# A change to a kernel

A Trainium2 kernel in Tile for eight cores. Each change is traced through the code before it is run; then its result is given, and at the end why.

## The inputs

From the reference program:

~~~python
D_MODEL = 2048
BATCH = 1
SEQ = 256
DEPTH = 1
HEAD_DIM = 128
A_HEADS = 4
A_WIDTH = A_HEADS * HEAD_DIM
A_BLOCK = 256
A_TOPK = 3
A_QCHUNK = 32
RPE_BUCKETS = 32
RPE_MAX_DIST = 128
B_HEADS = 4
B_DK = 128
B_DV = 256
B_KWIDTH = B_HEADS * B_DK
B_VWIDTH = B_HEADS * B_DV
B_LOWRANK = 16
B_GATE_NORM = 16.0
B_CHUNK = 64
C_GROUPS = 4
C_GROUP_DIM = 128
C_WIDTH = C_GROUPS * C_GROUP_DIM
C_CHUNK = 128
N_BRANCH = 3
D_FF = 4 * D_MODEL
EPS = 1e-6
NEG_INF = -1e30
IN_WIDTHS = (A_WIDTH, A_WIDTH, A_WIDTH, B_KWIDTH, B_KWIDTH, B_VWIDTH, B_VWIDTH, B_LOWRANK, C_WIDTH, C_WIDTH, D_MODEL, D_MODEL, D_MODEL)
IN_WIDTH = sum(IN_WIDTHS)
kernel_name = "hybrid_moba_gla_gmlp_block"
_first_inputs = setup_float32
_narrow_inputs = setup_float32
~~~

The reference program's inputs, by name, type and shape, before any split over the cores:

~~~text
x: bfloat16 [1, 256, 2048]
rpe_table: bfloat16 [32, 4]
norm1_g: bfloat16 [1, 2048]
w_in: bfloat16 [1, 2048, 11792]
q_norm_g: bfloat16 [1, 128]
k_norm_g: bfloat16 [1, 128]
gla_lr_w: bfloat16 [1, 16, 512]
gla_lr_b: bfloat16 [1, 512]
gla_out_g: bfloat16 [1, 256]
sg_ln_g: bfloat16 [1, 512]
sg_ln_b: bfloat16 [1, 512]
sg_w: bfloat16 [1, 4, 128, 128]
sg_b: bfloat16 [1, 4, 128]
w_br_a: bfloat16 [1, 512, 2048]
w_br_b: bfloat16 [1, 1024, 2048]
w_br_c: bfloat16 [1, 512, 2048]
w_o: bfloat16 [1, 2048, 2048]
norm2_g: bfloat16 [1, 2048]
w_ff1: bfloat16 [1, 2048, 8192]
w_ff2: bfloat16 [1, 8192, 2048]
~~~

## The kernel

This version passes the check below. Parts that the changes do not touch are left out, as marked.

~~~python
import contextlib
import math
import numpy as np
import concourse.bass as bass
from concourse import mybir
BF = mybir.dt.bfloat16
F32 = mybir.dt.float32
ACT = mybir.ActivationFunctionType
OP = mybir.AluOpType
AX = mybir.AxisListType
EPS = 1e-6
NEG = -1e30
GROUP = [list(range(8))]
C8 = ("core_a", "core_b", "hbm")
def input_shard_spec():
    return {
        "w_br_a": (None, None, C8),
        "w_br_b": (None, None, C8),
        "w_br_c": (None, None, C8),
        "w_o": (None, None, C8),
        "norm2_g": (None, C8),
        "w_ff1": (None, None, C8),
        "w_ff2": (None, None, C8),
    }
# ... lines 25 to 32 left out
    basis = np.zeros((33, 512), np.float32)
    valid = dist >= 0
    basis[bucket[valid], j[valid]] = 1.0
    basis[32, ~valid] = NEG
    return basis
def kernel(tc, ins, outs):
# ... lines 39 to 42 left out
    scr = nc.dram_tensor("bias_scr", [2, 128, 512], BF)
    DEP = mybir.DependencyInfo(mybir.DependencyClass.Sync, mybir.DependencyReason.DATA)
    chain = []
    holds = []
    def load(dst, src, depth=4):
        d = nc.sync.dma_start(out=dst, in_=src)
        for w in holds:
            tc.add_manual_dep(d.ins, w, DEP, reason="load behind exchange")
        holds.clear()
        if len(chain) >= depth:
            tc.add_manual_dep(d.ins, chain[-depth], DEP, reason="bounded loads in flight")
        chain.append(d.ins.name)
    with contextlib.ExitStack() as st:
        st.enter_context(tc.manual_schedule(engines={mybir.EngineType.SP, mybir.EngineType.PE, mybir.EngineType.Activation, mybir.EngineType.DVE}))
        K = st.enter_context(tc.sbuf_pool(name="keep", bufs=1))
        PG = st.enter_context(tc.psum_pool(name="pg", bufs=2))
        PT = st.enter_context(tc.psum_pool(name="pt", bufs=2))
        PM = st.enter_context(tc.psum_pool(name="pm", bufs=4))
        def mmt(w=512):
            return PM.tile([128, 512], F32, name="mm")
        def gt_():
            return PG.tile([128, 512], F32, name="gg")
        def trt():
            return PT.tile([128, 8, 128], BF, name="tr")
        wbr = K.tile([128, 16, 256], BF, name="wbr")
        wo = K.tile([128, 16, 256], BF, name="wo")
        w1 = K.tile([128, 16, 1024], BF, name="w1")
        w2 = K.tile([128, 64, 256], BF, name="w2")
        gth = K.tile([128, 6, 256], BF, name="gth")
        ypay = K.tile([128, 512], BF, name="ypay")
        yall = K.tile([128, 8, 512], BF, name="yall")
        mpay = K.tile([128, 512], BF, name="mpay")
        mall = [K.tile([128, 8, 256], BF, name=f"mall{j}") for j in range(2)]
        hpay = K.tile([128, 512], BF, name="hpay")
        hall = [K.tile([128, 8, 256], BF, name=f"hall{j}") for j in range(2)]
        xo = K.tile([128, 2, 256], BF, name="xo")
        xoT = K.tile([128, 2, 256], F32, name="xoT")
        g2 = K.tile([128, 2], F32, name="g2")
        g2h = K.tile([128, 2], F32, name="g2h")
        hrow = K.tile([128, 2, 256], F32, name="hrow")
        ssq = K.tile([128, 2], F32, name="ssq")
        w1v = ins["w_ff1"][0].rearrange("(k p) c -> p k c", p=128)
        w2v = ins["w_ff2"][0].rearrange("(r q m p) c -> p r q m c", p=128, q=4, m=2)
        w2s = w2[:].rearrange("p (r q m) c -> p r q m c", q=4, m=2)
        def load_w1(q):
            for b in range(4):
                load(w1[:, 4 * b:4 * b + 4, q * 256:(q + 1) * 256], w1v[:, 4 * b:4 * b + 4, q * 256:(q + 1) * 256])
        def load_w2(q):
            for b in range(4):
                rr = slice(4 * (b // 2), 4 * (b // 2) + 4)
                load(w2s[:, rr, q, b % 2], w2v[:, rr, q, b % 2])
        ident = K.tile([128, 128], BF, name="ident")
        g2b = K.tile([128, 2], BF, name="g2b")
        identf = K.tile([128, 128], F32, name="identf")
        g1r = K.tile([16, 128], BF, name="g1r")
        tab4 = K.tile([33, 4], BF, name="tab4")
        basis = wo[0:33, 0:2, :].rearrange("p a b -> p (a b)")
        x = w1[:, 0:4, :].rearrange("p (t a) b -> p t (a b)", t=2)
        xv = ins["x"][0].rearrange("(t p) d -> p t d", p=128)
        for c in range(4):
            load(x[:, :, c * 512:(c + 1) * 512], xv[:, :, c * 512:(c + 1) * 512])
            if c == 0:
                nc.sync.dma_start(out=g1r[:], in_=ins["norm1_g"][0, :].rearrange("(k p) -> k p", p=128))
        nc.scalar.dma_start(out=tab4[0:32, :], in_=ins["rpe_table"][:, :])
        warm = K.tile([128, 512], BF, name="warm")
        nc.vector.memset(warm[:], 0.0)
        pid = nc.partition_id()
        mhalf = K.tile([128, 2], F32, name="mhalf")
        nc.vector.memset(mhalf[:], -0.5)
        def rsq(ap):
            nc.gpsimd.tensor_tensor(out=ap, in0=ap, in1=mhalf[:, 0:ap.shape[1]], op=OP.pow)
        ones = K.tile([128, 128], F32, name="ones")
        nc.gpsimd.memset(ones[:], 1.0)
        nc.gpsimd.affine_select(out=identf[:], in_=ones[:], pattern=[[-1, 128]], compare_op=OP.is_equal, fill=0.0, base=0, channel_multiplier=1)
        nc.vector.tensor_copy(ident[:], identf[:])
        nc.gpsimd.dma_start(out=basis, in_=c_basis[:, :])
        nc.vector.memset(tab4[32:33, :], 1.0)
        with tc.collective(replica_groups=GROUP, shared_outs=[yall[:]] + [m[:] for m in mall] + [m[:] for m in hall], sems=5) as cc:
            def post(E, gate_full, gate_half):
# ... lines 122 to 124 left out
                def ya(i, t):
                    return yall[:, 1 + 4 * (i // 2), (i % 2) * 256 + t * 128:(i % 2) * 256 + t * 128 + 128]
                def yb_(i, t):
                    return yall[:, 2 * (i // 2), (i % 2) * 256 + t * 128:(i % 2) * 256 + t * 128 + 128]
                def yc(g, t):
                    return yall[:, 3 + 4 * t, g * 128:(g + 1) * 128]
                with tc.sbuf_pool(name="mid", bufs=1) as M:
                    def merge(t):
                        acc = None
                        for gi, src, base, n in ((0, ya, 0, 4), (2, yc, 12, 4), (1, yb_, 4, 8)):
# ... lines 135 to 138 left out
                            m = M.tile([128, 256], F32, name=f"m{gi}", bufs=2)
                            nc.vector.scalar_tensor_tensor(out=m[:], in0=gth[:, gi * 2 + t, :], scalar=1.0, in1=ps[:, 0:256], op0=OP.add, op1=OP.mult)
                            if acc is not None:
                                dst = mpay[:, t * 256:(t + 1) * 256] if gi == 1 else m[:]
                                last = nc.vector.tensor_tensor(out=dst, in0=acc[:], in1=m[:], op=OP.add)
                            acc = m
                        inc = cc.remote_dma_broadcast_einops(mall[t][:], mpay[:, t * 256:(t + 1) * 256], remote_sem=cc.sems[1 + t], repeat="R p f -> S p R f")
                        cc.wait_inc(cc.sems[1 + t], inc, acquire=[mall[t][:]])
                        return last
                    def project(t):
                        ps = mmt()
                        for j in range(2):
                            for k in range(16):
                                nc.tensor.matmul(ps[:, j * 128:(j + 1) * 128], lhsT=wo[:, k, j * 128:(j + 1) * 128], rhs=mall[t][:, k // 2, (k % 2) * 128:(k % 2) * 128 + 128], start=(k == 0), stop=(k == 15))
                        for j in range(2):
                            last = nc.vector.scalar_tensor_tensor(out=hpay[:, t * 256 + j * 128:t * 256 + (j + 1) * 128], in0=ps[:, j * 128:(j + 1) * 128], scalar=g2h[:, j:j + 1], in1=xoT[:, j, t * 128:(t + 1) * 128], op0=OP.mult, op1=OP.add)
                        inc = cc.remote_dma_broadcast_einops(hall[t][:], hpay[:, t * 256:(t + 1) * 256], remote_sem=cc.sems[3 + t], repeat="R p f -> S p R f")
                        cc.wait_inc(cc.sems[3 + t], inc, acquire=[hall[t][:]])
                        return last
                    def rows(t):
                        ps = mmt()
                        for k in range(16):
                            nc.tensor.matmul(ps[:, 0:256], lhsT=mall[t][:, k // 2, (k % 2) * 128:(k % 2) * 128 + 128], rhs=wo[:, k, :], start=(k == 0), stop=(k == 15))
                        nc.vector.scalar_tensor_tensor(out=hrow[:, t, :], in0=ps[:, 0:256], scalar=0.5, in1=xo[:, t, :], op0=OP.mult, op1=OP.add)
                        hj = M.tile([128, 256], F32, name="hj")
                        nc.scalar.activation(out=hj[:], in_=hrow[:, t, :], func=ACT.Square, accum_out=ssq[:, t:t + 1])
                    for _ in gate_full(2, 1):
                        pass
# ... lines 167 to 172 left out
                    for i in range(2):
                        for j in range(2):
                            nc.tensor.transpose(pt[:, j * 2 + i, :], xo[:, i, j * 128:(j + 1) * 128], ident[:])
                    for j in range(2):
                        nc.vector.tensor_scalar(out=xoT[:, j, :], in0=pt[:, j * 2:j * 2 + 2, :].rearrange("p a b -> p (a b)"), scalar1=g2[:, j:j + 1], scalar2=None, op0=OP.mult)
# ... lines 178 to 182 left out
                    project(0)
                    rows(0)
                    h1 = project(1)
                    rows(1)
                    holds.append(h1.ins.name)
                    load_w1(3)
            with tc.sbuf_pool(name="early", bufs=1) as E:
                xT = E.tile([128, 16, 256], BF, name="xT")
                wbuf = E.tile([128, 16, 1024], BF, name="wbuf")
                wg = E.tile([128, 3, 16, 256], BF, name="wg")
                rstd = E.tile([128, 2], F32, name="rstd")
                rbc = E.tile([128, 256], F32, name="rbc")
                ss4 = E.tile([128, 2, 2], F32, name="ss4")
                rb = E.tile([128, 2, 128], F32, name="rb")
                g1T = E.tile([128, 16], F32, name="g1T")
                def front(tables, heat):
                    nc.scalar.preload_act_table_set(tables)
                    wps = mmt()
                    for _ in range(heat):
                        nc.tensor.matmul(wps[:], lhsT=warm[:, 0:128], rhs=warm[:], start=True, stop=True)
                    gp = trt()
                    nc.tensor.transpose(gp[:, 0, 0:16], g1r[:], ident[0:16, 0:16])
                    nc.vector.tensor_copy(g1T[:], gp[:, 0, 0:16])
                    def sq(h, i):
                        nc.scalar.activation(out=w2[:, 60:64, :].rearrange("p a b -> p (a b)"), in_=x[:, i, h * 1024:(h + 1) * 1024], func=ACT.Square, accum_out=ss4[:, i, h:h + 1])
                    for c in range(8):
                        if c % 2 == 0:
                            ps = trt()[:, 0:4, :]
                        else:
                            ps = PG.tile([128, 8, 128], BF, name="gg")[:, 0:4, :]
                        for kk in range(2):
                            for i in range(2):
                                nc.tensor.transpose(ps[:, kk * 2 + i, :], x[:, i, (2 * c + kk) * 128:(2 * c + kk + 1) * 128], ident[:])
                        for _ in range(2):
                            nc.tensor.matmul(wps[:, 0:128], lhsT=warm[:, 0:128], rhs=warm[:, 0:128], start=True, stop=True)
                        if c in (3, 6):
                            for kk in range(2):
                                nc.scalar.activation(out=xT[:, 2 * c + kk, :], in_=ps[:, 2 * kk:2 * kk + 2, :].rearrange("p a b -> p (a b)"), func=ACT.Copy, scale=g1T[:, 2 * c + kk:2 * c + kk + 1])
                        else:
                            nc.vector.tensor_tensor(out=xT[:, 2 * c:2 * c + 2, :], in0=ps.rearrange("p (k i) t -> p k (i t)", i=2), in1=g1T[:, 2 * c:2 * c + 2].rearrange("p (k o) -> p k o", o=1).to_broadcast([128, 2, 256]), op=OP.mult)
                        if c in (0, 4):
                            sq(0, c // 4)
                    sq(1, 0)
                    sq(1, 1)
                    nc.vector.tensor_tensor(out=rstd[:], in0=ss4[:, :, 0], in1=ss4[:, :, 1], op=OP.add)
                    nc.vector.tensor_scalar(out=rstd[:], in0=rstd[:], scalar1=1.0 / 2048, scalar2=EPS, op0=OP.mult, op1=OP.add)
                    rsq(rstd[:])
                    nc.vector.tensor_copy(rb[:], rstd[:].rearrange("p (i o) -> p i o", o=1).to_broadcast([128, 2, 128]))
                def make_rbc():
                    psr = mmt()
                    for i in range(2):
                        nc.tensor.matmul(psr[:, i * 128:(i + 1) * 128], lhsT=rb[:, i, :], rhs=identf[:], start=True, stop=True)
                    nc.vector.tensor_copy(rbc[:], psr[:, 0:256])
                def load_gates():
                    for gi in (0, 2, 1):
                        off = 5648 + 2048 * gi
                        for b in range(4):
                            load(wg[:, gi, 4 * b:4 * b + 4], w_in[:, 4 * b:4 * b + 4, bass.ds(pid * 256 + off, 256)], 4 if gi == 0 else 3)
                    load_wbr()
                    nc.sync.dma_start(out=xo[:], in_=xv[:, :, bass.ds(pid * 256, 256)])
                    nc.sync.dma_start(out=g2b[:], in_=ins["norm2_g"][0, :].rearrange("(j p) -> p j", p=128))
                def gate_full(gi, j):
                    ps = gt_()
                    for k in range(16):
                        nc.tensor.matmul(ps[:, 0:256], lhsT=wg[:, gi, k, j * 128:(j + 1) * 128], rhs=xT[:, k, :], start=(k == 0), stop=(k == 15))
                        if k < 15:
                            yield
                    gl = E.tile([128, 256], F32, name="gl", bufs=2)
                    nc.vector.tensor_tensor(out=gl[:], in0=ps[:, 0:256], in1=rbc[:], op=OP.mult)
                    nc.scalar.activation(out=gth[:, gi * 2:gi * 2 + 2, j * 128:(j + 1) * 128], in_=gl[:].rearrange("p (t c) -> p t c", t=2), func=ACT.Tanh, scale=0.5)
                    yield
                def gate_half(gi, t):
                    ps = gt_()
                    ts = slice(t * 128, (t + 1) * 128)
                    for j in range(2):
                        for k in range(16):
                            nc.tensor.matmul(ps[:, j * 128:(j + 1) * 128], lhsT=wg[:, gi, k, j * 128:(j + 1) * 128], rhs=xT[:, k, ts], start=(k == 0), stop=(k == 15))
                    gl = E.tile([128, 256], F32, name="gl", bufs=2)
                    nc.vector.tensor_tensor(out=gl[:].rearrange("p (j t) -> p j t", j=2), in0=ps[:, 0:256].rearrange("p (j t) -> p j t", j=2), in1=rbc[:, ts].rearrange("p (o t) -> p o t", o=1).to_broadcast([128, 2, 128]), op=OP.mult)
                    nc.scalar.activation(out=gth[:, gi * 2 + t, :], in_=gl[:], func=ACT.Tanh, scale=0.5)
                def gate_seq():
                    for gi, j in ((0, 0), (0, 1), (2, 0)):
                        yield from gate_full(gi, j)
                def send_y():
                    inc = cc.remote_dma_broadcast_einops(yall[:], ypay[:], remote_sem=cc.sems[0], repeat="R p f -> S p R f")
                    cc.wait_inc(cc.sems[0], inc, acquire=[yall[:]])
                fill = []
                def pump(n=10 ** 6):
                    for _ in range(n):
                        if next(fill[0], 1) == 1:
                            break
                def start_gates():
                    fill[:] = [gate_seq()]
                def load_wbr():
                    for n, base, cnt in (("w_br_a", 0, 4), ("w_br_c", 12, 4), ("w_br_b", 4, 8)):
                        for b in range(cnt // 4):
                            load(wbr[:, base + 4 * b:base + 4 * b + 4], ins[n][0].rearrange("(k p) c -> p k c", p=128)[:, 4 * b:4 * b + 4])
                def arm_b(A):
# ... lines 281 to 284 left out
                    lrw = A.tile([16, 128], BF, name="lrw")
                    lrb16 = A.tile([128, 1], BF, name="lrb16")
                    ong = A.tile([128, 256], BF, name="ong")
                    for w, off, n in ((wv, 2560, 256), (wk, 2048, 128), (wq, 1536, 128), (wr, 3584, 256)):
                        for b in range(4):
                            if off == 2560:
                                nc.sync.dma_start(out=wbuf[:, 4 * b:4 * b + 4, 256:272], in_=w_in[:, 4 * b:4 * b + 4, 4608:4624])
                            load(w[:, 4 * b:4 * b + 4, :], w_in[:, 4 * b:4 * b + 4, bass.ds(h * n + off, n)])
                        if n == 256 and off == 2560:
                            nc.sync.dma_start(out=lrw[:], in_=ins["gla_lr_w"][0][:, bass.ds(h * 128, 128)])
                            nc.sync.dma_start(out=lrb16[:], in_=ins["gla_lr_b"][0, bass.ds(h * 128, 128)].rearrange("(p o) -> p o", o=1))
                            nc.sync.dma_start(out=ong[:], in_=ins["gla_out_g"][0:1, :].to_broadcast([128, 256]))
                    load_gates()
                    front("natural_log_exp_and_others", 0)
                    gm = A.tile([128, 2, 64], F32, name="gm")
                    nc.gpsimd.affine_select(out=gm[:].rearrange("p a b -> p (a b)"), in_=ones[:], pattern=[[1, 128]], compare_op=OP.is_ge, fill=0.0, base=0, channel_multiplier=-1)
                    nc.gpsimd.affine_select(out=gm[:, 1, :], in_=gm[:, 1, :], pattern=[[0, 64]], compare_op=OP.is_ge, fill=0.0, base=-64, channel_multiplier=1)
                    gmi = A.tile([128, 128], mybir.dt.uint32, name="gmi")
                    nc.gpsimd.tensor_copy(gmi[:], gm[:].rearrange("p a b -> p (a b)"))
                    rmask = A.tile([128, 4, 64], F32, name="rmask")
                    nc.gpsimd.memset(rmask[:], 1.0)
                    nc.gpsimd.memset(rmask[:, :, 0:1], 0.0)
                    qz = A.tile([128, 3, 128], BF, name="qz")
                    nc.gpsimd.memset(qz[:], 0.0)
                    a_sb = A.tile([128, 2, 128], BF, name="a_sb")
                    nc.gpsimd.memset(a_sb[:], 0.0)
                    lrb = A.tile([128, 1], F32, name="lrb")
                    hr = A.tile([128, 2], F32, name="hr")
# ... lines 313 to 316 left out
                    lrs = A.tile([128, 2, 16], BF, name="lrs")
                    v = A.tile([128, 2, 256], BF, name="v")
# ... lines 319 to 321 left out
                    def k_mm(k0, k1):
                        for k in range(k0, k1):
                            nc.tensor.matmul(pk[:, 0:256], lhsT=wk[:, k, :], rhs=xT[:, k, :], start=(k == 0), stop=(k == 15))
# ... lines 325 to 327 left out
                    lrT = A.tile([16, 2, 128], BF, name="lrT")
# ... lines 329 to 336 left out
                    az = A.tile([128, 256], F32, name="az")
                    mz = A.tile([128, 256], F32, name="mz")
# ... lines 339 to 343 left out
                    bc = A.tile([128, 256], F32, name="bc")
                    nc.vector.tensor_tensor_scan(out=bc[:], data0=rmask[:].rearrange("p a b -> p (a b)"), data1=mz[:], initial=0.0, op0=OP.mult, op1=OP.add)
                    ep = A.tile([128, 256], F32, name="ep")
                    en = A.tile([128, 256], F32, name="en")
                    ed = A.tile([128, 256], F32, name="ed")
                    epr = A.tile([128, 256], F32, name="epr")
# ... lines 350 to 355 left out
                    kinv = A.tile([128, 256], BF, name="kinv")
                    kend = A.tile([128, 256], BF, name="kend")
                    qd = A.tile([128, 256], BF, name="qd")
# ... lines 359 to 371 left out
                    rs = A.tile([128, 2, 256], F32, name="rs")
                    rl = A.tile([128, 2, 256], F32, name="rl")
                    nc.vector.tensor_scalar(out=hr[:], in0=rstd[:], scalar1=0.5, scalar2=None, op0=OP.mult)
                    def r_mm(i, k0, k1):
                        for k in range(k0, k1):
                            nc.tensor.matmul(pr[i][:, 0:256], lhsT=xT[:, k, i * 128:(i + 1) * 128], rhs=wr[:, k, :], start=(k == 0), stop=(k == 15))
                    def r_ev(i):
                        nc.scalar.activation(out=rs[:, i, :], in_=pr[i][:, 0:256], func=ACT.Tanh, scale=hr[:, i:i + 1])
                        nc.vector.scalar_tensor_tensor(out=rl[:, i, :], in0=pr[i][:, 0:256], scalar=hr[:, i:i + 1], in1=ong[:], op0=OP.mult, op1=OP.mult)
                        nc.vector.scalar_tensor_tensor(out=rs[:, i, :], in0=rs[:, i, :], scalar=1.0, in1=rl[:, i, :], op0=OP.add, op1=OP.mult)
# ... lines 382 to 384 left out
                    kes = A.tile([128, 2, 128], BF, name="kes")
# ... lines 386 to 393 left out
                    S = [A.tile([128, 256], BF, name=f"S{c}") for c in range(3)]
# ... lines 395 to 405 left out
                    oss = A.tile([128, 2], F32, name="oss")
                    yb = A.tile([128, 2, 256], BF, name="yb")
# ... lines 408 to 421 left out
                    def y_ev(i):
                        r_ev(i)
                        nc.vector.scalar_tensor_tensor(out=yb[:, i, :], in0=po[i][:, 0:256], scalar=oss[:, i:i + 1], in1=rs[:, i, :], op0=OP.mult, op1=OP.mult)
# ... lines 425 to 437 left out
                def arm_a(A):
                    chain.clear()
                    a = pid // 4
                    wq, wk, wv = wbuf[:, :, 0:256], wbuf[:, :, 256:512], wbuf[:, :, 512:768]
                    qg16 = A.tile([128, 2], BF, name="qg16")
                    for w, off in ((wq, 0), (wk, 512), (wv, 1024)):
                        for b in range(4):
                            load(w[:, 4 * b:4 * b + 4, :], w_in[:, 4 * b:4 * b + 4, bass.ds(a * 256 + off, 256)])
                        if off == 0:
                            nc.sync.dma_start(out=qg16[:, 0:1], in_=ins["q_norm_g"][0, :].rearrange("(p o) -> p o", o=1))
                            nc.sync.dma_start(out=qg16[:, 1:2], in_=ins["k_norm_g"][0, :].rearrange("(p o) -> p o", o=1))
                    load_gates()
                    front("exp_and_others", 3)
                    def rows(w, mid=None):
                        ps = [mmt() for _ in range(2)]
                        for k in range(16):
                            if k == 12 and mid is not None:
                                mid()
                            for i in range(2):
                                nc.tensor.matmul(ps[i][:, 0:256], lhsT=xT[:, k, i * 128:(i + 1) * 128], rhs=w[:, k, :], start=(k == 0), stop=(k == 15))
                        return ps
                    pq = rows(wq)
                    tabb = A.tile([33, 2, 128], BF, name="tabb")
                    nc.vector.tensor_copy(tabb[:], tab4[:, bass.ds(a * 2, 2)].rearrange("p (h o) -> p h o", o=1).to_broadcast([33, 2, 128]))
                    rrs = A.tile([128, 2, 512], BF, name="rrs")
                    for hh in range(2):
                        pb = gt_()
                        nc.tensor.matmul(pb[:], lhsT=tabb[:, hh, :], rhs=basis, start=True, stop=True)
                        nc.scalar.copy(rrs[:, hh, :], pb[:])
                    nc.scalar.dma_start(out=scr[:, :, :].rearrange("h p j -> p h j"), in_=rrs[:])
                    bias = A.tile([128, 2, 2, 256], BF, name="bias")
                    qkg = A.tile([128, 1], F32, name="qkg")
                    qgf = A.tile([128, 2], F32, name="qgf")
                    nc.vector.tensor_copy(qgf[:], qg16[:])
                    nc.vector.tensor_scalar(out=qkg[:], in0=qgf[:, 0:1], scalar1=qgf[:, 1:2], scalar2=128 ** -0.5, op0=OP.mult, op1=OP.mult)
                    r2 = A.tile([128, 2, 2], F32, name="r2")
                    r1 = A.tile([128, 2, 2], F32, name="r1")
                    r3 = rstd[:].rearrange("p (i o) -> p i o", o=1).to_broadcast([128, 2, 2])
                    nc.vector.tensor_copy(r1[:], r3)
                    nc.vector.scalar_tensor_tensor(out=r2[:], in0=r1[:], scalar=1.0 / 128, in1=r1[:], op0=OP.mult, op1=OP.mult)
                    qkT = A.tile([128, 2, 2, 256], BF, name="qkT")
                    qs = A.tile([128, 2, 2, 2], F32, name="qs")
                    mh4 = A.tile([128, 4], F32, name="mh4")
                    nc.gpsimd.memset(mh4[:], -0.5)
                    def norm(qi, pq):
                        s3 = qs[:, qi]
                        s4 = s3.rearrange("p i h -> p (i h)")
                        for i in range(2):
                            for hh in range(2):
                                qj = A.tile([128, 128], F32, name="qj", bufs=2)
                                nc.scalar.activation(out=qj[:], in_=pq[i][:, hh * 128:hh * 128 + 128], func=ACT.Square, accum_out=qs[:, qi, i, hh:hh + 1])
                        nc.vector.tensor_tensor(out=s3, in0=s3, in1=r2[:], op=OP.mult)
                        nc.vector.tensor_scalar(out=s4, in0=s4, scalar1=EPS, scalar2=None, op0=OP.add)
                        nc.gpsimd.tensor_tensor(out=s4, in0=s4, in1=mh4[:], op=OP.pow)
                        nc.vector.tensor_tensor(out=s3, in0=s3, in1=r1[:], op=OP.mult)
                        qn = A.tile([128, 2, 2, 128], BF, name="qn", bufs=2)
                        for i in range(2):
                            nc.vector.tensor_tensor(out=qn[:, i], in0=pq[i][:, 0:256].rearrange("p (h d) -> p h d", h=2), in1=qs[:, qi, i, :].rearrange("p (h o) -> p h o", o=1).to_broadcast([128, 2, 128]), op=OP.mult)
                        return qn
                    def flip(qi, qn):
                        pt = trt()
                        for hh in range(2):
                            for i in range(2):
                                nc.tensor.transpose(pt[:, hh * 2 + i, :], qn[:, i, hh, :], ident[:])
                        src = pt[:, 0:4, :].rearrange("p (h i) t -> p h (i t)", h=2)
                        if qi == 0:
                            nc.vector.tensor_scalar(out=qkT[:, 0], in0=src, scalar1=qkg[:], scalar2=None, op0=OP.mult)
                        else:
                            nc.scalar.copy(qkT[:, 1], src)
                    qn = norm(0, pq)
                    for i in range(2):
                        n = 128 * (i + 1)
                        nc.scalar.dma_start(out=bias[:, i, :, 0:n], in_=bass.AP(tensor=scr, offset=255 - 128 * i, ap=[[511, 128], [128 * 512, 2], [1, n]]))
                    pk = rows(wk, lambda: flip(0, qn))
                    kn = norm(1, pk)
                    v = A.tile([128, 2, 256], BF, name="va")
                    pv = rows(wv, lambda: flip(1, kn))
                    for i in range(2):
                        nc.scalar.activation(out=v[:, i, :], in_=pv[i][:, 0:256], func=ACT.Copy, scale=rstd[:, i:i + 1])
                    make_rbc()
                    start_gates()
                    pump(4)
                    pT = A.tile([128, 2, 3, 128], BF, name="pT")
                    units = [(hh, i) for hh in range(2) for i in range(2)]
                    ps_ = {}
                    def score(u):
                        hh, i = units[u]
                        n = 128 * (i + 1)
                        pc = mmt()
                        nc.tensor.matmul(pc[:, 0:n], lhsT=qkT[:, 0, hh, i * 128:(i + 1) * 128], rhs=qkT[:, 1, hh, 0:n], start=True, stop=True)
                        ps_[u] = (pc, n, i, hh, A.tile([128, 256], F32, name="sc", bufs=2), A.tile([128, 2], F32, name="mx", bufs=4), A.tile([128, 256], BF, name="p", bufs=4))
                    def expo(u):
                        pc, n, i, hh, sc, mx, p = ps_[u]
                        nc.vector.tensor_tensor(out=sc[:, 0:n], in0=pc[:, 0:n], in1=bias[:, i, hh, 0:n], op=OP.add)
                        nc.vector.tensor_reduce(out=mx[:, 0:1], in_=sc[:, 0:n], axis=AX.X, op=OP.max, negate=True)
                        nc.scalar.activation(out=p[:, 0:n], in_=sc[:, 0:n], func=ACT.Exp, bias=mx[:, 0:1], accum_out=mx[:, 1:2])
                    def soft(u):
                        pc, n, i, hh, sc, mx, p = ps_[u]
                        nc.vector.reciprocal(out=mx[:, 1:2], in_=mx[:, 1:2])
                        nc.vector.tensor_scalar(out=p[:, 0:n], in0=p[:, 0:n], scalar1=mx[:, 1:2], scalar2=None, op0=OP.mult)
                    def flip_p(u):
                        pc, n, i, hh, sc, mx, p = ps_[u]
                        pt = trt()
                        for b in range(i + 1):
                            nc.tensor.transpose(pt[:, b, :], p[:, b * 128:(b + 1) * 128], ident[:])
                        nc.scalar.copy(pT[:, hh, i:2 * i + 1, :], pt[:, 0:i + 1, :])
                    def outp(hh):
                        py = mmt()
                        vs = slice(hh * 128, hh * 128 + 128)
                        nc.tensor.matmul(py[:, 0:128], lhsT=v[:, 0, vs], rhs=pT[:, hh, 0, :], start=True, stop=True)
                        nc.tensor.matmul(py[:, 128:256], lhsT=v[:, 0, vs], rhs=pT[:, hh, 1, :], start=True, stop=False)
                        nc.tensor.matmul(py[:, 128:256], lhsT=v[:, 1, vs], rhs=pT[:, hh, 2, :], start=False, stop=True)
                        nc.vector.tensor_copy(ypay[:, hh * 256:(hh + 1) * 256], py[:, 0:256])
                    for u in range(4):
                        score(u)
                    expo(0)
                    expo(1)
                    soft(0)
                    pump(10)
                    flip_p(0)
                    expo(2)
                    soft(1)
                    pump(5)
                    flip_p(1)
                    expo(3)
                    soft(2)
                    pump(5)
                    flip_p(2)
                    outp(0)
                    soft(3)
                    pump(4)
                    flip_p(3)
                    pump(2)
                    outp(1)
                    send_y()
                    pump()
                def arm_c(A):
                    chain.clear()
                    half = pid // 4
                    wv, wu = wbuf[:, :, 0:512], wbuf[:, :, 512:1024]
                    lng = A.tile([128, 512], BF, name="lng")
                    lnb = A.tile([128, 512], BF, name="lnb")
                    sgb = A.tile([128, 512], BF, name="sgb")
                    sgw = A.tile([128, 4, 128], BF, name="sgw")
                    for w, off in ((wv, 5136), (wu, 4624)):
                        for b in range(8):
                            load(w[:, 2 * b:2 * b + 2], w_in[:, 2 * b:2 * b + 2, off:off + 512])
                        if off == 5136:
                            nc.sync.dma_start(out=sgw[:], in_=ins["sg_w"][0].rearrange("g t s -> t g s"))
                            nc.sync.dma_start(out=lng[:], in_=ins["sg_ln_g"][0:1, :].to_broadcast([128, 512]))
                            nc.sync.dma_start(out=lnb[:], in_=ins["sg_ln_b"][0:1, :].to_broadcast([128, 512]))
                            nc.sync.dma_start(out=sgb[:], in_=ins["sg_b"].rearrange("o g t -> o (g t)").to_broadcast([128, 512]))
                    load_gates()
                    front("gelu_apprx_tanh_and_others", 0)
                    xc = A.tile([128, 16, 128], BF, name="xc")
                    for b in range(4):
                        nc.vector.tensor_copy(xc[:, 4 * b:4 * b + 4], xT[:, 4 * b:4 * b + 4, bass.ds(half * 128, 128)])
                    rc = A.tile([128, 1], F32, name="rc")
                    nc.vector.tensor_copy(rc[:], rstd[:, bass.ds(half, 1)])
                    cm = A.tile([128, 128], F32, name="cm")
                    nc.gpsimd.affine_select(out=cm[:], in_=ones[:], pattern=[[1, 128]], compare_op=OP.is_ge, fill=0.0, base=0, channel_multiplier=-1)
                    cmi = A.tile([128, 128], mybir.dt.uint16, name="cmi")
                    nc.gpsimd.tensor_copy(cmi[:], cm[:])
                    wT = A.tile([128, 4, 128], BF, name="wT")
# ... lines 602 to 606 left out
                    rbcc = A.tile([128, 128], F32, name="rbcc")
# ... lines 608 to 613 left out
                    gv = A.tile([128, 512], F32, name="gv")
                    mu = A.tile([128, 4], F32, name="mu")
                    nc.scalar.activation(out=gv[:], in_=pv[:], func=ACT.Gelu_apprx_tanh, scale=rc[:], accum_out=mu[:, 0:1])
                    nc.vector.tensor_scalar(out=mu[:, 1:2], in0=mu[:, 0:1], scalar1=-1.0 / 512, scalar2=None, op0=OP.mult)
                    gj = A.tile([128, 512], F32, name="gj")
# ... lines 619 to 623 left out
                    vl = A.tile([128, 512], BF, name="vl")
# ... lines 625 to 632 left out
                    ul = A.tile([128, 4, 128], F32, name="ul")
                    nc.vector.tensor_tensor(out=ul[:], in0=pu[:].rearrange("p (g t) -> p g t", g=4), in1=rbcc[:].rearrange("p (o t) -> p o t", o=1).to_broadcast([128, 4, 128]), op=OP.mult)
                    nc.scalar.activation(out=ul[:], in_=ul[:], func=ACT.Gelu_apprx_tanh)
                    mx = A.tile([128, 512], F32, name="mxc")
# ... lines 637 to 641 left out
                with tc.If(pid % 2 == 1) as odd:
                    with tc.If(pid % 4 == 1) as isa:
                        with tc.sbuf_pool(name="arma", bufs=1, reuse_waits="tile") as A:
                            arm_a(A)
                    with isa.Else():
                        with tc.sbuf_pool(name="armc", bufs=1, reuse_waits="tile") as A:
                            arm_c(A)
                with odd.Else():
                    with tc.sbuf_pool(name="armb", bufs=1, reuse_waits="tile") as A:
                        arm_b(A)
                post(E, gate_full, gate_half)
        with tc.sbuf_pool(name="late", bufs=1) as L:
            NP = 4
            apay = [L.tile([128, 516 if q == 0 else 512], BF, name=f"ap{q}") for q in range(NP)]
            aall = [L.tile([128, 8, 516 if q == 0 else 512], BF, name=f"aa{q}") for q in range(NP)]
            fpay = L.tile([128, 2, 256], BF, name="fpay")
            fall = [L.tile([128, 8, 256], BF, name=f"fall{i}") for i in range(2)]
            tot = L.tile([128, 2], F32, name="tot")
            with tc.collective(replica_groups=GROUP, shared_outs=[a[:] for a in aall] + [f[:] for f in fall], sems=NP + 2) as cc:
                nc.vector.tensor_copy(apay[0][:, 512:514], ssq[:])
                nc.vector.tensor_tensor(out=apay[0][:, 514:516], in0=ssq[:], in1=apay[0][:, 512:514], op=OP.subtract)
                def ffn1(q):
                    hh, t = q // 2, q % 2
                    for b in range(2):
                        ps = mmt()
                        for mm in range(2):
                            m = hh * 4 + b * 2 + mm
                            for k in range(16):
                                nc.tensor.matmul(ps[:, mm * 128:(mm + 1) * 128], lhsT=w1[:, k, m * 128:(m + 1) * 128], rhs=hall[t][:, k // 2, (k % 2) * 128:(k % 2) * 128 + 128], start=(k == 0), stop=(k == 15))
                        rl = L.tile([128, 256], F32, name="rl", bufs=2)
                        nc.scalar.activation(out=rl[:], in_=ps[:, 0:256], func=ACT.Relu)
                        last = nc.vector.tensor_tensor(out=apay[q][:, b * 256:(b + 1) * 256], in0=rl[:], in1=rl[:], op=OP.mult)
                    inc = cc.remote_dma_broadcast_einops(aall[q][:], apay[q][:], remote_sem=cc.sems[q], repeat="R p f -> S p R f")
                    cc.wait_inc(cc.sems[q], inc, acquire=[aall[q][:]])
                    return last
                for q in range(NP):
                    last = ffn1(q)
                    if q == NP - 1:
                        holds.append(last.ins.name)
                    load_w2(q)
                tot4 = L.tile([128, 4], F32, name="tot4")
                nc.vector.tensor_reduce(out=tot4[:], in_=aall[0][:, :, 512:516].rearrange("p r t -> p t r"), axis=AX.X, op=OP.add)
                nc.vector.tensor_tensor(out=tot[:], in0=tot4[:, 0:2], in1=tot4[:, 2:4], op=OP.add)
                nc.vector.tensor_scalar(out=tot[:], in0=tot[:], scalar1=1.0 / 2048, scalar2=EPS, op0=OP.mult, op1=OP.add)
                nc.vector.reciprocal(out=tot[:], in_=tot[:])
                pf = [gt_() for _ in range(2)]
                ov = out.rearrange("(t p) (r c) -> t p r c", p=128, r=8)
                for q in range(NP):
                    hh, t = q // 2, q % 2
                    for mm in range(4):
                        for r in range(8):
                            nc.tensor.matmul(pf[t][:, 0:256], lhsT=aall[q][:, r, mm * 128:(mm + 1) * 128], rhs=w2[:, r * 8 + hh * 4 + mm, :], start=(hh == 0 and r == 0 and mm == 0), stop=(hh == 1 and r == 7 and mm == 3))
                    if hh == 0:
                        continue
                    nc.vector.scalar_tensor_tensor(out=fpay[:, t, :], in0=pf[t][:, 0:256], scalar=tot[:, t:t + 1], in1=hrow[:, t, :], op0=OP.mult, op1=OP.add)
                    inc = cc.remote_dma_broadcast_einops(fall[t][:], fpay[:, t, :], remote_sem=cc.sems[NP + t], repeat="R p f -> S p R f")
                    cc.wait_inc(cc.sems[NP + t], inc, acquire=[fall[t][:]])
                    nc.sync.dma_start(out=ov[t], in_=fall[t][:])
~~~

## The check

Each version is built for the chip and then run in the instruction-level simulator with its race detector on. The run must end, and the outputs must be finite and agree with the reference within bounds. A version can fail by a data race, a semaphore race, a deadlock, NaN or inf, wrong values, a read of memory that it has not written, or a refusal by the build. The simulator fills memory that was never written with NaN and refuses most reads of bytes that still belong to an earlier tile. Tile gives a tile its slot at its first write; tiles of one tag take their slots in the order in which the code first writes them, while other ready work may be reordered; a deadlock over slots is found when the kernel is built. The race detector takes semaphore waits and drains, with what follows from them, as order. Queue order serves between TensorE's matmuls and transposes, except in the row-tile case below; on another engine it does not order a compute instruction's write after an earlier compute instruction's read, whatever the distance. It also counts as data races, when nothing orders them, two engines on one PSUM bank and 32-partition quadrant, reads included; two matmuls from different row tiles of one tiling mode into one bank and quadrant; and two Pool instructions in which different Q7 cores both read or both write the same 16 partitions, the cores being counted from each operand's start partition. A wait on an engine's compute instruction covers its earlier compute instructions. Most reads of SBUF or PSUM bytes last written under another tensor's name are refused, padding included.

## Change 1, to the kernel above

~~~diff
--- before.py
+++ after.py
@@ -93,6 +93,7 @@
                 load(w2s[:, rr, q, b % 2], w2v[:, rr, q, b % 2])
         ident = K.tile([128, 128], BF, name="ident")
         g2b = K.tile([128, 2], BF, name="g2b")
+        uT = K.tile([128, 256], F32, name="uT")
         identf = K.tile([128, 128], F32, name="identf")
         g1r = K.tile([16, 128], BF, name="g1r")
         tab4 = K.tile([33, 4], BF, name="tab4")
@@ -150,6 +151,8 @@
                         for j in range(2):
                             for k in range(16):
                                 nc.tensor.matmul(ps[:, j * 128:(j + 1) * 128], lhsT=wo[:, k, j * 128:(j + 1) * 128], rhs=mall[t][:, k // 2, (k % 2) * 128:(k % 2) * 128 + 128], start=(k == 0), stop=(k == 15))
+                        if t == 1:
+                            nc.scalar.activation(out=uT[:], in_=ps[:, 0:256], func=ACT.Copy, scale=0.5)
                         for j in range(2):
                             last = nc.vector.scalar_tensor_tensor(out=hpay[:, t * 256 + j * 128:t * 256 + (j + 1) * 128], in0=ps[:, j * 128:(j + 1) * 128], scalar=g2h[:, j:j + 1], in1=xoT[:, j, t * 128:(t + 1) * 128], op0=OP.mult, op1=OP.add)
                         inc = cc.remote_dma_broadcast_einops(hall[t][:], hpay[:, t * 256:(t + 1) * 256], remote_sem=cc.sems[3 + t], repeat="R p f -> S p R f")
@@ -183,7 +186,6 @@
                     project(0)
                     rows(0)
                     h1 = project(1)
-                    rows(1)
                     holds.append(h1.ins.name)
                     load_w1(3)
             with tc.sbuf_pool(name="early", bufs=1) as E:
@@ -213,7 +215,7 @@
                         for kk in range(2):
                             for i in range(2):
                                 nc.tensor.transpose(ps[:, kk * 2 + i, :], x[:, i, (2 * c + kk) * 128:(2 * c + kk + 1) * 128], ident[:])
-                        for _ in range(2):
+                        for _ in range(1):
                             nc.tensor.matmul(wps[:, 0:128], lhsT=warm[:, 0:128], rhs=warm[:, 0:128], start=True, stop=True)
                         if c in (3, 6):
                             for kk in range(2):
@@ -224,6 +226,7 @@
                             sq(0, c // 4)
                     sq(1, 0)
                     sq(1, 1)
+                def finish_rstd():
                     nc.vector.tensor_tensor(out=rstd[:], in0=ss4[:, :, 0], in1=ss4[:, :, 1], op=OP.add)
                     nc.vector.tensor_scalar(out=rstd[:], in0=rstd[:], scalar1=1.0 / 2048, scalar2=EPS, op0=OP.mult, op1=OP.add)
                     rsq(rstd[:])
@@ -296,6 +299,7 @@
                             nc.sync.dma_start(out=ong[:], in_=ins["gla_out_g"][0:1, :].to_broadcast([128, 256]))
                     load_gates()
                     front("natural_log_exp_and_others", 0)
+                    finish_rstd()
                     gm = A.tile([128, 2, 64], F32, name="gm")
                     nc.gpsimd.affine_select(out=gm[:].rearrange("p a b -> p (a b)"), in_=ones[:], pattern=[[1, 128]], compare_op=OP.is_ge, fill=0.0, base=0, channel_multiplier=-1)
                     nc.gpsimd.affine_select(out=gm[:, 1, :], in_=gm[:, 1, :], pattern=[[0, 64]], compare_op=OP.is_ge, fill=0.0, base=-64, channel_multiplier=1)
@@ -447,7 +451,10 @@
                             nc.sync.dma_start(out=qg16[:, 0:1], in_=ins["q_norm_g"][0, :].rearrange("(p o) -> p o", o=1))
                             nc.sync.dma_start(out=qg16[:, 1:2], in_=ins["k_norm_g"][0, :].rearrange("(p o) -> p o", o=1))
                     load_gates()
+                    tabb = A.tile([33, 2, 128], BF, name="tabb")
+                    nc.vector.tensor_copy(tabb[:], tab4[:, bass.ds(a * 2, 2)].rearrange("p (h o) -> p h o", o=1).to_broadcast([33, 2, 128]))
                     front("exp_and_others", 3)
+                    finish_rstd()
                     def rows(w, mid=None):
                         ps = [mmt() for _ in range(2)]
                         for k in range(16):
@@ -457,14 +464,6 @@
                                 nc.tensor.matmul(ps[i][:, 0:256], lhsT=xT[:, k, i * 128:(i + 1) * 128], rhs=w[:, k, :], start=(k == 0), stop=(k == 15))
                         return ps
                     pq = rows(wq)
-                    tabb = A.tile([33, 2, 128], BF, name="tabb")
-                    nc.vector.tensor_copy(tabb[:], tab4[:, bass.ds(a * 2, 2)].rearrange("p (h o) -> p h o", o=1).to_broadcast([33, 2, 128]))
-                    rrs = A.tile([128, 2, 512], BF, name="rrs")
-                    for hh in range(2):
-                        pb = gt_()
-                        nc.tensor.matmul(pb[:], lhsT=tabb[:, hh, :], rhs=basis, start=True, stop=True)
-                        nc.scalar.copy(rrs[:, hh, :], pb[:])
-                    nc.scalar.dma_start(out=scr[:, :, :].rearrange("h p j -> p h j"), in_=rrs[:])
                     bias = A.tile([128, 2, 2, 256], BF, name="bias")
                     qkg = A.tile([128, 1], F32, name="qkg")
                     qgf = A.tile([128, 2], F32, name="qgf")
@@ -505,11 +504,17 @@
                         else:
                             nc.scalar.copy(qkT[:, 1], src)
                     qn = norm(0, pq)
+                    rrs = A.tile([128, 2, 512], BF, name="rrs")
+                    for hh in range(2):
+                        pb = gt_()
+                        nc.tensor.matmul(pb[:], lhsT=tabb[:, hh, :], rhs=basis, start=True, stop=True)
+                        nc.scalar.copy(rrs[:, hh, :], pb[:])
+                    nc.scalar.dma_start(out=scr[:, :, :].rearrange("h p j -> p h j"), in_=rrs[:])
+                    pk = rows(wk, lambda: flip(0, qn))
+                    kn = norm(1, pk)
                     for i in range(2):
                         n = 128 * (i + 1)
                         nc.scalar.dma_start(out=bias[:, i, :, 0:n], in_=bass.AP(tensor=scr, offset=255 - 128 * i, ap=[[511, 128], [128 * 512, 2], [1, n]]))
-                    pk = rows(wk, lambda: flip(0, qn))
-                    kn = norm(1, pk)
                     v = A.tile([128, 2, 256], BF, name="va")
                     pv = rows(wv, lambda: flip(1, kn))
                     for i in range(2):
@@ -525,7 +530,7 @@
                         n = 128 * (i + 1)
                         pc = mmt()
                         nc.tensor.matmul(pc[:, 0:n], lhsT=qkT[:, 0, hh, i * 128:(i + 1) * 128], rhs=qkT[:, 1, hh, 0:n], start=True, stop=True)
-                        ps_[u] = (pc, n, i, hh, A.tile([128, 256], F32, name="sc", bufs=2), A.tile([128, 2], F32, name="mx", bufs=4), A.tile([128, 256], BF, name="p", bufs=4))
+                        ps_[u] = (pc, n, i, hh, A.tile([128, 256], F32, name="sc", bufs=4), A.tile([128, 2], F32, name="mx", bufs=4), A.tile([128, 256], BF, name="p", bufs=4))
                     def expo(u):
                         pc, n, i, hh, sc, mx, p = ps_[u]
                         nc.vector.tensor_tensor(out=sc[:, 0:n], in0=pc[:, 0:n], in1=bias[:, i, hh, 0:n], op=OP.add)
@@ -550,22 +555,16 @@
                         nc.vector.tensor_copy(ypay[:, hh * 256:(hh + 1) * 256], py[:, 0:256])
                     for u in range(4):
                         score(u)
-                    expo(0)
-                    expo(1)
-                    soft(0)
-                    pump(10)
+                        expo(u)
+                    for u in range(4):
+                        soft(u)
+                    pump(26)
                     flip_p(0)
-                    expo(2)
-                    soft(1)
-                    pump(5)
                     flip_p(1)
-                    expo(3)
-                    soft(2)
-                    pump(5)
+                    pump(3)
                     flip_p(2)
                     outp(0)
-                    soft(3)
-                    pump(4)
+                    pump(2)
                     flip_p(3)
                     pump(2)
                     outp(1)
@@ -592,6 +591,7 @@
                     xc = A.tile([128, 16, 128], BF, name="xc")
                     for b in range(4):
                         nc.vector.tensor_copy(xc[:, 4 * b:4 * b + 4], xT[:, 4 * b:4 * b + 4, bass.ds(half * 128, 128)])
+                    finish_rstd()
                     rc = A.tile([128, 1], F32, name="rc")
                     nc.vector.tensor_copy(rc[:], rstd[:, bass.ds(half, 1)])
                     cm = A.tile([128, 128], F32, name="cm")
@@ -652,14 +652,21 @@
                 post(E, gate_full, gate_half)
         with tc.sbuf_pool(name="late", bufs=1) as L:
             NP = 4
-            apay = [L.tile([128, 516 if q == 0 else 512], BF, name=f"ap{q}") for q in range(NP)]
-            aall = [L.tile([128, 8, 516 if q == 0 else 512], BF, name=f"aa{q}") for q in range(NP)]
+            apay = [L.tile([128, 516 if q == 1 else 512], BF, name=f"ap{q}") for q in range(NP)]
+            aall = [L.tile([128, 8, 516 if q == 1 else 512], BF, name=f"aa{q}") for q in range(NP)]
             fpay = L.tile([128, 2, 256], BF, name="fpay")
             fall = [L.tile([128, 8, 256], BF, name=f"fall{i}") for i in range(2)]
             tot = L.tile([128, 2], F32, name="tot")
             with tc.collective(replica_groups=GROUP, shared_outs=[a[:] for a in aall] + [f[:] for f in fall], sems=NP + 2) as cc:
-                nc.vector.tensor_copy(apay[0][:, 512:514], ssq[:])
-                nc.vector.tensor_tensor(out=apay[0][:, 514:516], in0=ssq[:], in1=apay[0][:, 512:514], op=OP.subtract)
+                def stats():
+                    ps = gt_()
+                    for j in range(2):
+                        nc.tensor.transpose(ps[:, j * 128:(j + 1) * 128], uT[:, j * 128:(j + 1) * 128], identf[:])
+                    nc.vector.tensor_tensor(out=hrow[:, 1, :], in0=ps[:, 0:256], in1=xo[:, 1, :], op=OP.add)
+                    hj = L.tile([128, 256], F32, name="hj")
+                    nc.scalar.activation(out=hj[:], in_=hrow[:, 1, :], func=ACT.Square, accum_out=ssq[:, 1:2])
+                    nc.vector.tensor_copy(apay[1][:, 512:514], ssq[:])
+                    nc.vector.tensor_tensor(out=apay[1][:, 514:516], in0=ssq[:], in1=apay[1][:, 512:514], op=OP.subtract)
                 def ffn1(q):
                     hh, t = q // 2, q % 2
                     for b in range(2):
@@ -675,12 +682,14 @@
                     cc.wait_inc(cc.sems[q], inc, acquire=[aall[q][:]])
                     return last
                 for q in range(NP):
+                    if q == 1:
+                        stats()
                     last = ffn1(q)
                     if q == NP - 1:
                         holds.append(last.ins.name)
                     load_w2(q)
                 tot4 = L.tile([128, 4], F32, name="tot4")
-                nc.vector.tensor_reduce(out=tot4[:], in_=aall[0][:, :, 512:516].rearrange("p r t -> p t r"), axis=AX.X, op=OP.add)
+                nc.vector.tensor_reduce(out=tot4[:], in_=aall[1][:, :, 512:516].rearrange("p r t -> p t r"), axis=AX.X, op=OP.add)
                 nc.vector.tensor_tensor(out=tot[:], in0=tot4[:, 0:2], in1=tot4[:, 2:4], op=OP.add)
                 nc.vector.tensor_scalar(out=tot[:], in0=tot[:], scalar1=1.0 / 2048, scalar2=EPS, op0=OP.mult, op1=OP.add)
                 nc.vector.reciprocal(out=tot[:], in_=tot[:])
~~~

### Trace

1. The diff in order:
   - `uT`, [128,256] F32, joins pool `keep` (1,024 B per partition).
   - `project(1)` gains a ScalarE Copy of its `mm` bank into `uT`, scale 0.5.
   - `rows(1)` goes from `post`.
   - The front loop issues one warm matmul per trip instead of two, on `wps`.
   - The tail of `front` becomes `finish_rstd`, called in three arms.
   - `tabb` moves before `front`. The `rrs`/`pb` block moves behind `norm(0, pq)`, and the bias loads move behind `norm(1, pk)`.
   - `sc` goes from 2 to 4 slots; score, exp and softmax are regrouped and the pump counts change.
   - The four statistic columns move from `apay[0]`/`aall[0]` to index 1.
   - `stats()` takes a `gg` bank, transposes `uT`, and writes `hrow[:, 1]`, `ssq[:, 1:2]` and `apay[1][:, 512:516]`.

2. Space, in bytes per partition.
   - `keep`: `wbr`+`wo` 16,384; `w1`+`w2` 65,536; `gth` 3,072; `ypay`, `mpay`, `hpay`, `xo`, `warm` 5,120; `yall` 8,192; `mall`+`hall` 16,384; `xoT`+`hrow` 4,096; `ident`, `identf`, `g1r`, `ones` 1,536; `uT` 1,024. Sum 121,344.
   - `early`: `xT` 8,192, `wbuf` 32,768, `wg` 24,576, `rbc` 1,024, `rb` 1,024, `gl` 2,048. Sum 69,632; together 190,976.
   - Arm a: `tabb` 512, `rrs`, `bias`, `qkT` 6,144, `qj` 1,024, `qn` 2,048, `va` 1,024, `pT` 1,536, `sc` 4,096, `p` 2,048. Sum 18,432; total 209,408 plus under 1 KiB of small tiles, below 212,992.
   - Arm b, printed tiles: `lrw` 256, `ong` 512, `gm`, `gmi` 1,024, `rmask` 1,024, `qz` 768, `a_sb` 512, `lrs` 64, `v` 1,024, `lrT` 512, seven F32 rows 7,168, `kinv`/`kend`/`qd` 1,536, `rs`, `rl` 4,096, `kes` 512, `S` 1,536, `yb` 1,024. Sum 21,568; total 212,544.
   - The small tiles `g2`, `g2h`, `ssq`, `g2b`, `tab4`, `mhalf`, `rstd`, `ss4`, `g1T`, `lrb16`, `lrb`, `hr`, `oss` hold 154 B raw. At 32 B granularity they take 448 B, which makes exactly 212,992, the 224 − 16 KiB that the Trainium skill's SBUF page calls about 208 KiB usable. The printed sum fits with nothing to spare. Some lines of arm b are left out, so a further tile there cannot be excluded; no printed line exceeds the limit.

3. Does the new ScalarE read collide with VectorE on the bank of `project(1)`? `nc.scalar.activation(out=uT[:], in_=ps[:, 0:256]...)` and the two `scalar_tensor_tensor` reads touch one bank and the same quadrants. The Trainium skill's PSUM page counts even two reads by different engines as a collision. Both accesses go through one tile `ps`, and Tile serializes two engines on one bank of a tensor. VectorE therefore waits for the copy. The bank's next `mm` tenant waits for the release of all accessors.

4. Does `uT` hold what `stats` needs? `project` forms `ps[c, j*128+token]` from `lhsT=wo[:, k, j*128...]`. Transposing block j gives `[token, j*128+c]`, already scaled by 0.5. Adding `xo[:, 1, :]` gives the former `0.5*ps + xo` of `rows(1)`, apart from summation order. The transpose is F32 in, F32 `identf`, F32 `gg` out, 256 columns in one bank. Its only writer runs in `post`, on every core, under the name `uT`. The values agree.

5. Readers of `hrow[:, 1]` and `ssq[:, 1:2]`. The removed `rows(1)` was the only other writer of them.
   - In the late loop: q=0 runs `ffn1(0)` and sends a 512-wide `apay[0]`. At q=1 `stats()` writes `hrow`, then Square with `accum_out`, then both column pairs of `apay[1]`, and only then `ffn1(1)` sends all 516 columns.
   - `ssq[:, 0:1]` still comes from `rows(0)`.
   - The reduce reads `aall[1][:, :, 512:516]`, filled under `cc.sems[1]` with `acquire=[aall[1][:]]`. Shapes 516 match at payload and receiver; matmul slices stop at column 512 for every q.
   - No column is read unwritten.

6. Waits lost with `rows(1)`: it read `mall[1]`, `wo`, `xo`. None is rewritten in the printed code afterwards. `load_w1(3)` still hangs on `h1`, the last VectorE instruction of `project(1)`. The `hj` of `stats` comes from pool `late` and is written before any read.

7. The `gg` slots in the late part: `stats` takes one and VectorE's add releases it; `pf` then needs two, after all four `ffn1` calls. Nothing that releases the stats bank stands behind `pf`. No cycle.

8. `finish_rstd`: it reads `ss4`, whose four entries come from `sq(0,0)`, `sq(0,1)`, `sq(1,0)`, `sq(1,1)` in `front`. In arms a and b the call follows `front` at once. In arm c four `xc` copies come first, which read only `xT`, and `rc` reads `rstd` after the call. In arm b `rstd` and `rb` have later readers only. With heat 0 the first write of `wps` is still the warm matmul of c=0, and nobody reads it.

9. Arm a before the scores. `tabb` reads `tab4`, whose DMA and memset stand before the collective; `basis` sits in `wo` and is still read inside the arm. TensorE: `rows(wq)`, two `pb` matmuls, `rows(wk)` with `flip(0)`. ScalarE: four Squares on `pq`, two `rrs` copies, the `scr` store, Squares on `pk`, the `bias` loads. The store still precedes the loads in code, so the tracked DRAM dependency keeps its direction. Each `pb` needs only a front `gg` slot, released by evictions in `front`.

10. `mm` slots, four in order: `wps` 0, `pq` 1 and 2, `pk` 3 and 0, `pv` 1 and 2, `psr` 3, scores 0, 1, 2, 3. Each new tenant waits for earlier reads: `pq` by `qn`, `pk` by `kn`, `pv` by the `va` copies, `psr` by `rbc`. `outp(0)` takes slot 0, read by `expo(0)` long before in VectorE order; `outp(1)` takes slot 1 likewise. Could the regrouping tie VectorE and ScalarE in a ring? VectorE issues the adds and maxima of units 0 to 3, then reciprocals; ScalarE issues exps 0 to 3, each needing only its own unit's maximum. `sc`, `mx` and `p` have four slots, so no unit waits for another's release.

11. Pump trips: three gates of 16 yields give 48. `pump(4)` plus `pump(26)` reaches 30: gate 0 finishes at 16, gate 1 stands at 14. `flip_p(0)` needs `soft(0)`, already issued on VectorE ahead of gate 0's `gl`. `pump(3)` reaches 33, gate 1 ends at 32 and gate 2 takes the bank that gate 0's `gl` read released. `pump(2)`, `pump(2)` reach 37, and the final `pump()` drains the rest. `outp(0)` follows `flip_p(0)` and `flip_p(1)`; `outp(1)` follows both flips of head 1. Every `pT` block is written first, and Exp and Tanh share the preloaded set.

12. Weighing: no race, cycle or unwritten read appears. The riskiest new access is the double use of `project(1)`'s bank, closed by both engines reading the one tracked tile `ps`. What remains is arm b's space, which lands on the limit with the printed tiles, and unseen lines could tip it. The forecast is a pass, with a build refusal for space as the chief alternative.

Verdict before the run: it passes the check (chance of passing: 82 in 100).

### Result

The version was refused by the build.

~~~text
ValueError: Not enough space for pool "armb" with 21.1875 kb per partition, max_allocated=0 in MemoryType.SB. There was 21.03125 kb per partition left
Pool allocated at kernel.py:717
~~~

## Trying a fix

The message says that pool `armb` needs 21.1875 kb (21,696 B) per partition, while 21.03125 kb (21,536 B) is left: 160 B short. `armb` opens while `keep` and `early` are held. The change leaves `early` and arm b's tiles as they were, but adds `uT`, [128,256] F32, to `keep`: 1,024 B. Without it 22,560 B would be left, 864 B more than arm b needs. A repair can hold `project(1)`'s halved product until `stats` without new bytes. `hrow[:, 1, :]` has the same shape and dtype. With `rows(1)` gone, nothing uses it before `stats`, whose add overwrites it after both transposes have read it. Shrinking arm b would touch code outside the change, and `warm` has the size but is BF.

~~~diff
--- before.py
+++ after.py
@@ -94,5 +94,4 @@
         ident = K.tile([128, 128], BF, name="ident")
         g2b = K.tile([128, 2], BF, name="g2b")
-        uT = K.tile([128, 256], F32, name="uT")
         identf = K.tile([128, 128], F32, name="identf")
         g1r = K.tile([16, 128], BF, name="g1r")
@@ -153,5 +152,5 @@
                                 nc.tensor.matmul(ps[:, j * 128:(j + 1) * 128], lhsT=wo[:, k, j * 128:(j + 1) * 128], rhs=mall[t][:, k // 2, (k % 2) * 128:(k % 2) * 128 + 128], start=(k == 0), stop=(k == 15))
                         if t == 1:
-                            nc.scalar.activation(out=uT[:], in_=ps[:, 0:256], func=ACT.Copy, scale=0.5)
+                            nc.scalar.activation(out=hrow[:, 1, :], in_=ps[:, 0:256], func=ACT.Copy, scale=0.5)
                         for j in range(2):
                             last = nc.vector.scalar_tensor_tensor(out=hpay[:, t * 256 + j * 128:t * 256 + (j + 1) * 128], in0=ps[:, j * 128:(j + 1) * 128], scalar=g2h[:, j:j + 1], in1=xoT[:, j, t * 128:(t + 1) * 128], op0=OP.mult, op1=OP.add)
@@ -662,5 +661,5 @@
                     ps = gt_()
                     for j in range(2):
-                        nc.tensor.transpose(ps[:, j * 128:(j + 1) * 128], uT[:, j * 128:(j + 1) * 128], identf[:])
+                        nc.tensor.transpose(ps[:, j * 128:(j + 1) * 128], hrow[:, 1, j * 128:(j + 1) * 128], identf[:])
                     nc.vector.tensor_tensor(out=hrow[:, 1, :], in0=ps[:, 0:256], in1=xo[:, 1, :], op=OP.add)
                     hj = L.tile([128, 256], F32, name="hj")
~~~

Arm b gets 22.03125 kb for 21.1875 kb; arm a's printed tiles, larger `sc` included, also fit. The new risk is the in-place use of `hrow[:, 1, :]`: the add reads the PSUM tile that both transposes fill, so it follows their reads, and Tile tracks the same tile besides. `rows(0)` writes only row 0. The refusal came before any run, so a fault hidden in the regrouped arms remains possible, but none shows in the code. Chance of passing: 88 in 100.

The patched version passed the check.

The run confirms that all arms now fit and that the regrouped arms and `stats` are sound in the simulator; the patched version was not run on a chip. The patch cures the fault and gives up nothing of the change: `hrow[:, 1, :]` holds the halved product, and the add there already follows the transposes that read it. `xoT[:, :, 0:128]`, dead after `project(0)`, would have been another place in the printed lines.

## Why change 1 failed

Pools that are open together must fit together in one partition; this rule comes from the message. A tile in `keep` is therefore charged against every arm, even one that is used only after the arms have closed. Before the change `keep` already held such tiles, `hrow` and `hpay` among them, but not `uT`, and the slack that remained under the largest arm protected these lines. The build refuses the version, so there is no program.

The trace in hindsight. Step 2 went wrong. Its addition holds up on a recount: 190,976 B for the large tiles of `keep` and `early`, 21,568 B for `armb`, 448 B of small tiles, 212,992 B in all. It then treated that number as an exact limit: "The printed sum fits with nothing to spare."

The SBUF page of the Trainium skill says only "≈208 KiB usable"; nothing established that the builder leaves every byte of it to these pools. The message leaves 160 B less than the trace's count does, and the printed lines do not show where those bytes are. With zero slack, any reserve decides the case against the change.

The remark that arm b might hold a further unseen tile pointed the wrong way, since its printed tiles, four small ones included, account for all that the pool asks for. Step 12 then ranked the refusal as merely the chief alternative. Its reading that no race, cycle or unwritten read appears is borne out by the patched version, which keeps the rest of the change and passes.

To carry over. When a change adds a tile to a pool that stays open under every arm, add up all open pools with the largest arm, small tiles rounded up to 32 B. A sum that meets an approximate limit exactly should be read as a probable refusal rather than a fit.
